# A change to a kernel

A Trainium2 kernel in Tile. Each change is traced through the code before it is run; then its result is given, and at the end why.

## The inputs

From the reference program:

~~~python
D_MODEL = 1024
BATCH = 1
SEQ = 256
DEPTH = 1
MEM_LEN = 256
NSA_HEADS = 8
NSA_GROUPS = 2
NSA_HPG = NSA_HEADS // NSA_GROUPS
NSA_DH = D_MODEL // 16
NSA_WIDTH = NSA_HEADS * NSA_DH
KV_WIDTH = NSA_GROUPS * NSA_DH
CMP_LEN = 32
CMP_STRIDE = 16
SEL_BLOCK = 64
SEL_TOP = 16
WINDOW = 512
NSA_QBLOCK = 64
CONV_WIDTH = D_MODEL // 2
CONV_K = 31
GLA_HEADS = 4
GLA_DK = D_MODEL // 16
GLA_DV = D_MODEL // 8
GLA_RANK = 16
GLA_TAU = 16.0
GLA_CHUNK = 64
REL_BUCKETS = 32
REL_MAX_DIST = 128
XA_HEADS = 4
XA_DH = D_MODEL // XA_HEADS
N_EXPERTS = 32
TOP_K = 4
D_EXPERT = D_MODEL
SWIGLU_ALPHA = 1.702
SWIGLU_LIMIT = 7.0
MOE_BLOCK = 128
N_BRANCH = 3
BRANCH_WIDTH = D_MODEL // 2
DEEPNORM_ALPHA = (2 * DEPTH) ** 0.25
DEEPNORM_BETA = (8 * DEPTH) ** -0.25
IN_SIZES = (NSA_WIDTH, 6 * KV_WIDTH, 3 * NSA_HEADS, 2 * CONV_WIDTH,
            GLA_HEADS * GLA_DK, GLA_HEADS * GLA_DK, GLA_HEADS * GLA_DV, GLA_RANK,
            GLA_HEADS * GLA_DV, N_BRANCH * D_MODEL)
~~~

The reference program's inputs, by name, type and shape:

~~~text
x: float32 [1, 256, 1024]
mem: float32 [1, 256, 1024]
rel_bias: float32 [32, 8]
w_in: float32 [1, 1024, 6952]
cmp_pe: float32 [1, 2, 32, 64]
cmp_w1: float32 [1, 2, 32, 64, 64]
cmp_b1: float32 [1, 2, 64]
cmp_w2: float32 [1, 2, 64, 64]
conv_w: float32 [1, 31, 512]
conv_b: float32 [1, 512]
conv_norm_g: float32 [1, 512]
conv_norm_b: float32 [1, 512]
gla_gate_w: float32 [1, 16, 256]
gla_gate_b: float32 [1, 256]
gla_norm_g: float32 [1, 128]
w_branch: float32 [1, 3, 512, 1024]
w_out: float32 [1, 1024, 1024]
xa_wq: float32 [1, 1024, 1024]
xa_wkv: float32 [1, 1024, 2048]
xa_wo: float32 [1, 1024, 1024]
router_w: float32 [1, 1024, 32]
router_b: float32 [1, 32]
expert_w_gu: float32 [1, 32, 1024, 2048]
expert_b_gu: float32 [1, 32, 2048]
expert_w_down: float32 [1, 32, 1024, 1024]
expert_b_down: float32 [1, 32, 1024]
norm_g: float32 [1, 3, 1024]
norm_b: float32 [1, 3, 1024]
~~~

## The kernel

This version passes the check below. Parts that the changes do not touch are left out, as marked.

~~~python
import math
from contextlib import ExitStack
import numpy as np
import concourse.bass as bass
import concourse.tile as tile
from concourse import mybir
import concourse._compat as _compat
def _warn_once_fixed(msg, *args, **kwargs):
    kwargs.pop("level", None)
_compat.warn_once_per_call_stack = _warn_once_fixed
_compat.log.warn_once_per_call_stack = _warn_once_fixed
try:
    bass.log.warn_once_per_call_stack = _warn_once_fixed
except Exception:
    pass
F32 = mybir.dt.float32
F32R = mybir.dt.float32r
I32 = mybir.dt.int32
U32 = mybir.dt.uint32
AF = mybir.ActivationFunctionType
ALU = mybir.AluOpType
AX = mybir.AxisListType
ENG = mybir.EngineType
PSUM = bass.MemoryType.PSUM
DRAM = bass.MemoryType.DRAM
P = 128
S = 256
D = 1024
E = 32
CAP = 64
ALPHA = 2.0 ** 0.25
NEG = -1.0e30
TAPS = 31
NCMP = 15
R0 = 6
RM = 11
class Front:
    def __init__(self, tc, I, dbg):
        self.tc, self.nc, self.I, self.dbg = tc, tc.nc, I, dbg
    def dump(self, name, ap):
        if self.dbg and name in self.dbg:
            self.nc.sync.dma_start(self.dbg[name], ap)
    def copy(self, out, in_, scale=1.0):
        self.nc.scalar.activation(out, in_, AF.Copy, scale=scale)
    def split(self, h, l, src):
        self.copy(h, src)
        self.nc.vector.tensor_sub(l, src, h.bitcast(F32))
    def transpose(self, out, in_):
        k = in_.shape[0]
        self.nc.tensor.transpose(out, in_, self.ident[0:k, 0:k])
    def bank(self):
        return self.ps_s.tile([P, 512], F32, name="s")
    def wslot(self, w, r0, c0, n, pair=False):
        t = self.ring.tile([P, 4, 512], F32, name="w")
        self.nc.sync.dma_start(t[:, :, :n], w[r0:r0 + 512, c0:c0 + n].rearrange("(j p) c -> p j c", p=P))
        h = self.wsp.tile([P, 4, 512], F32R, name="wh")
        l = self.wsp.tile([P, 4, 512], F32R, name="wl")
        if pair:
            for j in range(4):
                hv, lv = (a[:, j, :].rearrange("p (i g d) -> p i g d", i=4, g=2) for a in (h, l))
                self.split(hv, lv, t[:, j, :].rearrange("p (g i d) -> p i g d", g=2, i=4))
        else:
            self.split(h[:, :, :n], l[:, :, :n], t[:, :, :n])
        return h, l
    def project(self, w, c0, n, outs, x, nslots=2, pair=False):
        nc = self.nc
        xh, xl = x
        nb = 1 + max(o[0] for o in outs)
        banks = []
        for b in range(nb):
            bk = self.ps_b.tile([P, 512], F32, name="big")
            banks.append(bk)
        seen = set()
        for s in range(nslots):
            wh, wl = self.wslot(w, s * 512, c0, n, pair)
            for j in range(4):
                kt = s * 4 + j
                last = kt == nslots * 4 - 1
                for o in outs:
                    b, off = o[0], o[1]
                    if o[2] == 'T':
                        ops = ((o[3](wh, j), xh[:, kt, :]), (o[3](wh, j), xl[:, kt, :]), (o[3](wl, j), xh[:, kt, :]))
                        dst = banks[b][:, off:off + S]
                    else:
                        t = o[4]
                        ts = slice(t * P, t * P + P)
                        a, z = o[3]
                        ops = ((xh[:, kt, ts], wh[:, j, a:z]), (xh[:, kt, ts], wl[:, j, a:z]), (xl[:, kt, ts], wh[:, j, a:z]))
                        dst = banks[b][:, off:off + z - a]
                    for i, (l, r) in enumerate(ops):
                        nc.tensor.matmul(dst, l, r, start=(b not in seen), stop=(last and i == 2), skip_group_check=True)
                        seen.add(b)
        return banks
    @staticmethod
    def col(a):
        return lambda w, j: w[:, j, a:a + P]
    def projT(self, w, c0, x, nslots=2, pair=False):
        return self.project(w, c0, 512, [(m // 2, (m % 2) * S, 'T', self.col(m * P)) for m in range(4)], x, nslots, pair)
    def projN(self, w, c0, x, nslots=2):
        return self.project(w, c0, 512, [(t, 0, 'N', (0, 512), t) for t in range(2)], x, nslots)
    def to_T(self, pool, nat, nk, name, nbufs=None):
        h = pool.tile([P, nk, S], F32R, name=name + "h", bufs=nbufs)
        l = pool.tile([P, nk, S], F32R, name=name + "l", bufs=nbufs)
        for k2 in range(nk // 2):
            b = self.bank()
            for k in range(2):
                for t in range(2):
                    self.transpose(b[:, k * S + t * P:k * S + t * P + P],
                                   nat[:, t, (k2 * 2 + k) * P:(k2 * 2 + k) * P + P])
            v = b[:].rearrange("p (k t) -> p k t", k=2)
            self.split(h[:, 2 * k2:2 * k2 + 2, :], l[:, 2 * k2:2 * k2 + 2, :], v)
        return h, l
    def bcast_rows(self, dst, src):
        n = src.shape[-1]
        self.nc.scalar.dma_start(dst, bass.AP(tensor=src.tensor, offset=src.offset, ap=[[0, P], [1, n]]))
    def consts(self, cst):
        nc, I = self.nc, self.I
        self.ident = cst.tile([P, P], F32, name="ident")
        self.ones = cst.tile([P, P], F32, name="ones")
        nc.vector.memset(self.ones[:], 1.0)
        nc.gpsimd.affine_select(out=self.ident[:], in_=self.ones[:], pattern=[[-1, P]], compare_op=ALU.is_equal,
                                fill=0.0, base=0, channel_multiplier=1)
        self.nhalf = cst.tile([P, 8], F32, name="nhalf")
        nc.vector.memset(self.nhalf[:], -0.5)
    def rpow(self, pool, out, in_, eps, n):
        v = pool.tile([P, 8], F32, name="rp")
        self.nc.vector.tensor_scalar_add(v[:, :n], in_, eps)
        self.nc.gpsimd.tensor_tensor(out=out, in0=v[:, :n], in1=self.nhalf[:, :n], op=ALU.pow)
    def norm(self, pool, r, out, gb):
        nc = self.nc
        st = pool.tile([P, 2, 6], F32, name="st")
        for c in range(2):
            nc.vector.bn_stats(st[:, c, :], r[:, c * 512:c * 512 + 512])
        mv = pool.tile([P, 2], F32, name="mv")
        nc.vector.bn_aggr(mv[:], st[:])
        rs = pool.tile([P, 1], F32, name="rs")
        self.rpow(pool, rs[:], mv[:, 1:2], 1e-5, 1)
        nc.vector.tensor_scalar(out, r, mv[:, 0:1], rs[:, 0:1], op0=ALU.subtract, op1=ALU.mult)
        nc.vector.tensor_mul(out, out, gb[:, 0, :])
        nc.vector.tensor_add(out, out, gb[:, 1, :])
    def rel_table(self, pool):
        nc, I = self.nc, self.I
        rel = pool.tile([33, 8], F32, name="rel")
        nc.vector.memset(rel[:], NEG)
        nc.scalar.dma_start(rel[0:32, :], I['rel_bias'])
        oh = pool.tile([33, 512], F32, name="oh")
        nc.scalar.dma_start(oh[:], I['onehot'])
        q = pool.tile([P, 8, 512], F32, name="relq")
        for h in range(8):
            b = self.bank()
            nc.tensor.matmul(b[:], rel[:, h:h + 1].to_broadcast([33, P]), oh[:], start=True, stop=True)
            if h % 2:
                nc.vector.tensor_copy(q[:, h, :], b[:])
            else:
                self.copy(q[:, h, :], b[:])
        skew = self.dram.tile([P, 8, 512], F32, name="skew")
        nc.scalar.dma_start(skew[:], q[:])
        return skew
    def rel_wide(self, wide, skew):
        d = skew[:]
        self.nc.scalar.dma_start(wide[:], bass.AP(tensor=d.tensor, offset=d.offset + 127,
                                                  ap=[[8 * 512 - 1, P], [512, 8], [1, 384]]))
    def conv_in(self, pool):
        nc, I = self.nc, self.I
        w = I['w_in']
        rows = pool.tile([34, 512], F32, name="crow")
        nc.scalar.dma_start(rows[0:TAPS, :], I['conv_w'])
        nc.scalar.dma_start(rows[31:32, :], I['conv_b'])
        nc.scalar.dma_start(rows[32:33, :], I['conv_norm_g'])
        nc.scalar.dma_start(rows[33:34, :], I['conv_norm_b'])
        self.cp = cp = pool.tile([P, 4, 34], F32, name="cp")
        b = self.bank()
        for m in range(4):
            self.transpose(b[:, m * 34:m * 34 + 34], rows[:, m * P:m * P + P])
        nc.vector.tensor_copy(cp[:], b[:, 0:136].rearrange("p (m k) -> p m k", m=4))
        u = pool.tile([P, 4, 30 + S], F32, name="cu")
        nc.vector.memset(u[:, :, 0:30], 0.0)
        sg = pool.tile([P, 4, S], F32, name="csg")
        gb = self.projT(w, 1816, self.x)
        for i in range(2):
            nc.scalar.activation(sg[:, 2 * i:2 * i + 2, :], gb[i][:].rearrange("p (m t) -> p m t", m=2), AF.Sigmoid)
        ab = self.projT(w, 1304, self.x)
        for i in range(2):
            nc.vector.tensor_mul(u[:, 2 * i:2 * i + 2, 30:], sg[:, 2 * i:2 * i + 2, :],
                                 ab[i][:].rearrange("p (m t) -> p m t", m=2))
        self.cu, self.csg = u, sg
    def conv_out(self, pool, opool):
        nc = self.nc
        u, cp = self.cu, self.cp
        y = pool.tile([P, 4, S], F32, name="cy")
        for m in range(4):
            nc.vector.tensor_scalar(y[:, m, :], u[:, m, 0:S], cp[:, m, 0:1], cp[:, m, 31:32], op0=ALU.mult, op1=ALU.add)
            for k in range(1, TAPS):
                nc.vector.scalar_tensor_tensor(y[:, m, :], u[:, m, k:k + S], cp[:, m, k:k + 1], y[:, m, :],
                                               op0=ALU.mult, op1=ALU.add)
        omean = pool.tile([P, P], F32, name="omean")
        nc.vector.memset(omean[:], 1.0 / 512)
        b = self.bank()
        for m in range(4):
            nc.tensor.matmul(b[:, 0:S], omean[:], y[:, m, :], start=(m == 0), stop=(m == 3))
        nc.vector.tensor_sub(y[:], y[:], b[:, None, 0:S].to_broadcast([P, 4, S]))
        sq = pool.tile([P, 4, S], F32, name="csg")
        nc.scalar.activation(sq[:], y[:], AF.Square)
        b = self.bank()
        for t in range(2):
            for m in range(4):
                nc.tensor.matmul(b[:, t:t + 1], sq[:, m, t * P:t * P + P], omean[:, 0:1], start=(m == 0), stop=(m == 3))
        rs = pool.tile([P, 2], F32, name="crs")
        self.rpow(pool, rs[:], b[:, 0:2], 1e-5, 2)
        b = self.bank()
        for t in range(2):
            nc.tensor.matmul(b[:, t * P:t * P + P], rs[:, t:t + 1].to_broadcast([P, P]), self.ident[:], start=True, stop=True)
        nc.vector.tensor_mul(y[:], y[:], b[:, None, 0:S].to_broadcast([P, 4, S]))
        for m in range(4):
            nc.vector.tensor_scalar(y[:, m, :], y[:, m, :], cp[:, m, 32:33], cp[:, m, 33:34], op0=ALU.mult, op1=ALU.add)
        sg = pool.tile([P, 4, S], F32, name="csg")
        nc.scalar.activation(sg[:], y[:], AF.Sigmoid)
        nc.vector.tensor_mul(y[:], y[:], sg[:])
        h = opool.tile([P, 4, S], F32R, name="boh")
        l = opool.tile([P, 4, S], F32R, name="bol")
        self.split(h[:], l[:], y[:])
        self.dump('conv', y[:])
        return h, l
    def gla_in(self, keep, pool):
        nc, I = self.nc, self.I
        w = I['w_in']
        self.gq = pool.tile([P, 2, S], F32, name="gq")
        self.gk = pool.tile([P, 2, S], F32, name="gk")
# ... lines 229 to 231 left out
        self.gv = pool.tile([P, 2, 512], F32, name="gv")
# ... lines 233 to 235 left out
        gg = pool.tile([P, P], F32, name="gg")
        self.bcast_rows(gg[:], I['gla_norm_g'])
        self.sgr = pool.tile([P, 2, 512], F32, name="sgr")
# ... lines 239 to 244 left out
    def misc_in(self, keep, pool):
        nc, I = self.nc, self.I
        w = I['w_in']
        mw = pool.tile([P, 8, 40], F32, name="mw")
        nc.scalar.dma_start(mw[:, :, 0:16], w[:, 3352:3368].rearrange("(j p) c -> p j c", p=P))
        nc.scalar.dma_start(mw[:, :, 16:40], w[:, 1280:1304].rearrange("(j p) c -> p j c", p=P))
        mh = pool.tile([P, 8, 40], F32R, name="mh")
        ml = pool.tile([P, 8, 40], F32R, name="ml")
# ... lines 253 to 262 left out
        ga = pool.tile([P, 2, 16], F32, name="ga")
        nc.vector.tensor_copy(ga[:], v[:, :, 0:16])
        self.ng = keep.tile([P, 2, 8, 3], F32, name="ng")
# ... lines 266 to 269 left out
        gaT = pool.tile([16, S], F32, name="gaT")
        nc.vector.tensor_copy(gaT[:], b[0:16, 0:S])
        gw = pool.tile([16, S], F32, name="gw")
# ... lines 273 to 276 left out
        z = pool.tile([P, 2, S], F32, name="gz")
        for m in range(2):
            nc.vector.tensor_scalar_add(z[:, m, :], b[:, m * S:m * S + S], self.rowc[:, m:m + 1])
        az = pool.tile([P, 2, S], F32, name="ge")
# ... lines 281 to 284 left out
        self.gB = pool.tile([P, 2, 2, P], F32, name="gB")
# ... lines 286 to 289 left out
    def gla(self, pool, opool):
        nc, I = self.nc, self.I
        lm = pool.tile([P, 6, P], I32, name="lm")
        nc.scalar.dma_start(lm[:], I['levels'])
        at = pool.tile([P, 2, 4, P], F32, name="gat")
        ax = pool.tile([P, 2, 2, P], F32, name="gax")
        nc.vector.memset(at[:], 0.0)
        B = self.gB[:].rearrange("p m t s -> p (m t s)")
        q = self.gq[:].rearrange("p m t -> p (m t)")
        k = self.gk[:].rearrange("p m t -> p (m t)")
        for lev in range(-1, 8):
            if lev < 0:
                L = R = None
            else:
# ... lines 304 to 306 left out
                dd = pool.tile([P, 512], F32, name="gd", bufs=2)
                xx = pool.tile([P, 512], F32, name="gx", bufs=3)
# ... lines 309 to 353 left out
        oc = pool.tile([P, 2, 512], F32, name="goc")
        for t in range(2):
# ... lines 356 to 362 left out
            ss = pool.tile([P, 4], F32, name="gss")
            junk = pool.tile([P, P], F32, name="junk")
# ... lines 365 to 367 left out
            rs = pool.tile([P, 4], F32, name="grs")
# ... lines 369 to 375 left out
    def nsa_in(self, pool):
        nc, I = self.nc, self.I
        w = I['w_in']
        self.nq = pool.tile([P, 4, S], F32, name="nq")
# ... lines 380 to 382 left out
        pe = pool.tile([16, 2, P], F32, name="pe")
# ... lines 384 to 388 left out
        peT = pool.tile([P, 2, 16], F32, name="peT")
# ... lines 390 to 392 left out
        self.nk = pool.tile([P, 2, S], F32, name="nk")
        self.nv = pool.tile([P, 2, 2, P], F32, name="nv")
        blk = pool.tile([P, 2, 16, 2, NCMP], F32, name="blk")
# ... lines 396 to 407 left out
        w1 = self.ring.tile([P, 2, 16, 64], F32, name="w")
        for kv in range(2):
            nc.sync.dma_start(w1[:, kv], I['cmp_w1'][kv].rearrange("(a b) d e -> (b d) a e", b=2))
        w2 = pool.tile([P, 64], F32, name="cw2")
# ... lines 412 to 417 left out
        y = pool.tile([P, 30], F32, name="cmy")
        nc.vector.tensor_scalar_add(y[:], b[:, 0:30], self.rowc[:, 2:3])
        t2 = pool.tile([P, 30], F32, name="cmt")
# ... lines 421 to 433 left out
        self.kc = pool.tile([P, NCMP], F32, name="kc")
        nc.vector.tensor_copy(self.kc[:], b[:, 0:NCMP])
        self.vc = pool.tile([NCMP, P], F32, name="vc")
        nc.vector.tensor_copy(self.vc[:], b2[0:NCMP, 0:P])
    def nsa(self, pool, opool, wide):
        nc = self.nc
        oa = pool.tile([P, 2, 512], F32, name="noa")
        for t in range(2):
            ts = slice(t * P, t * P + P)
            for br in range(3):
                acc = self.bank()
                sums = pool.tile([P, 8], F32, name="nsum")
                for g in range(2):
# ... lines 447 to 451 left out
                    s = pool.tile([P, 4, 16] if br == 0 else [P, 4, S], F32, name="nsc" if br == 0 else "ns", bufs=3)
# ... lines 453 to 462 left out
                    mx = pool.tile([P, 4], F32, name="nmx")
# ... lines 464 to 470 left out
                    for j in range(1 if br == 0 else t + 1):
# ... lines 472 to 475 left out
                        pt = pool.tile([P, 4, P], F32, name="npt", bufs=3)
# ... lines 477 to 486 left out
                cf = pool.tile([P, 8], F32, name="ncf")
# ... lines 488 to 496 left out
                else:
                    tmp = pool.tile([P, 8, 64], F32, name="ntmp")
# ... lines 499 to 502 left out
    def merge(self, pool, merged, br, o, first, last, mh, ml):
        nc, I = self.nc, self.I
        for half in range(2):
            g = pool.tile([P, 4, S], F32, name="mg")
# ... lines 507 to 521 left out
    def out_norm(self, pool, w, o, res, out, gb):
# ... lines 523 to 525 left out
        for c in range(4):
            bk = self.ps_b.tile([P, 512], F32, name="big")
# ... lines 528 to 543 left out
    def mem_kv(self, pool, kT, v):
        nc, I = self.nc, self.I
        mem = self.ring.tile([P, 2, D], F32, name="w")
        nc.sync.dma_start(mem[:], I['mem'].rearrange("(t p) d -> p t d", p=P))
        m = self.to_T(pool, mem, 8, "mem")
        for c in range(2):
            b = self.projT(I['xa_wkv'], c * 512, m)
            for i in range(2):
                self.copy(kT[:, c * 4 + 2 * i:c * 4 + 2 * i + 2, :], b[i][:].rearrange("p (m t) -> p m t", m=2))
        for c in range(2):
            b = self.projN(I['xa_wkv'], D + c * 512, m)
            for t in range(2):
                self.copy(v[:, t, c * 512:c * 512 + 512], b[t][:])
    def xattn(self, pool, x1, kT, v):
        nc, I = self.nc, self.I
        x1T = self.to_T(pool, x1, 8, "xo")
        q = pool.tile([P, 8, S], F32, name="xq")
        for c in range(2):
            b = self.projT(I['xa_wq'], c * 512, x1T)
            for i in range(2):
                self.copy(q[:, c * 4 + 2 * i:c * 4 + 2 * i + 2, :], b[i][:].rearrange("p (m t) -> p m t", m=2), scale=1.0 / 16)
        pt = pool.tile([P, 4, 2, S], F32, name="xpt")
        for t in range(2):
            ts = slice(t * P, t * P + P)
            p = pool.tile([P, 4, S], F32, name="xp", bufs=2)
            mx = pool.tile([P, 4], F32, name="xmx", bufs=2)
            sm = pool.tile([P, 4], F32, name="xsm", bufs=2)
            for h2 in range(2):
                b = self.bank()
                for hh in range(2):
                    h = h2 * 2 + hh
                    for kk in range(2):
                        nc.tensor.matmul(b[:, hh * S:hh * S + S], q[:, 2 * h + kk, ts], kT[:, 2 * h + kk, :],
                                         start=(kk == 0), stop=(kk == 1))
                nc.vector.tensor_reduce(mx[:, 2 * h2:2 * h2 + 2], b[:].rearrange("p (h k) -> p h k", h=2), axis=AX.X,
                                        op=ALU.max, negate=True)
                for hh in range(2):
                    h = h2 * 2 + hh
                    nc.scalar.activation(p[:, h, :], b[:, hh * S:hh * S + S], AF.Exp, bias=mx[:, h:h + 1],
                                         accum_out=sm[:, h:h + 1])
            nc.vector.reciprocal(sm[:], sm[:])
            for h in range(4):
                nc.vector.tensor_scalar_mul(p[:, h, :], p[:, h, :], sm[:, h:h + 1])
            for mt in range(2):
                b = self.bank()
                for h in range(4):
                    self.transpose(b[:, h * P:h * P + P], p[:, h, mt * P:mt * P + P])
                src = b[:].rearrange("p (h q) -> p h q", h=4)
                if mt:
                    self.copy(pt[:, :, mt, ts], src)
                else:
                    nc.vector.tensor_copy(pt[:, :, mt, ts], src)
        oh = pool.tile([P, 8, S], F32R, name="xoh")
        ol = pool.tile([P, 8, S], F32R, name="xol")
        for h in range(4):
            b = self.bank()
            for dt in range(2):
                for mt in range(2):
                    nc.tensor.matmul(b[:, dt * S:dt * S + S], v[:, mt, h * S + dt * P:h * S + dt * P + P], pt[:, h, mt, :],
                                     start=(mt == 0), stop=(mt == 1))
            self.split(oh[:, 2 * h:2 * h + 2, :], ol[:, 2 * h:2 * h + 2, :], b[:].rearrange("p (k t) -> p k t", k=2))
        return oh, ol
class Moe:
    def __init__(self, f, ring_of):
        self.f, self.nc, self.tc, self.I = f, f.nc, f.tc, f.I
        self.ring_of = ring_of
    def route(self, cst, wk, x2):
        nc, I, f = self.nc, self.I, self.f
        rw = wk.tile([P, 8, E], F32, name="rw", bufs=1)
        nc.scalar.dma_start(rw[:], I['router_w'].rearrange("(j p) e -> p j e", p=P))
        rb = wk.tile([P, E], F32, name="rb", bufs=1)
        f.bcast_rows(rb[:], I['router_b'])
        ioe = cst.tile([P, E], F32, name="ioe")
        nc.gpsimd.iota(ioe[:], pattern=[[1, E]], base=0, channel_multiplier=0, allow_small_or_imprecise_dtypes=True)
        tri = wk.tile([P, P], F32, name="tri", bufs=1)
        nc.gpsimd.affine_select(out=tri[:], in_=f.ones[:], pattern=[[1, P]], compare_op=ALU.is_gt, fill=0.0, base=0,
                                channel_multiplier=-1)
        xT = wk.tile([P, 8, S], F32, name="x2T", bufs=1)
        for k2 in range(4):
            b = f.bank()
            for k in range(2):
                for t in range(2):
                    f.transpose(b[:, k * S + t * P:k * S + t * P + P], x2[:, t, (k2 * 2 + k) * P:(k2 * 2 + k) * P + P])
            src = b[:].rearrange("p (k t) -> p k t", k=2)
            if k2 % 2:
                nc.vector.tensor_copy(xT[:, 2 * k2:2 * k2 + 2, :], src)
            else:
                f.copy(xT[:, 2 * k2:2 * k2 + 2, :], src)
        self.G = G = cst.tile([P, 2, E], F32, name="G")
        M = wk.tile([P, 2, E], F32, name="M", bufs=1)
        for t in range(2):
            b = f.bank()
            for kt in range(8):
                nc.tensor.matmul(b[:, 0:E], xT[:, kt, t * P:t * P + P], rw[:, kt, :], start=(kt == 0), stop=(kt == 7))
            lg = wk.tile([P, E], F32, name="lg")
            nc.vector.tensor_add(lg[:], b[:, 0:E], rb[:])
            m8 = wk.tile([P, 8], F32, name="m8")
            nc.vector.max(m8[:], lg[:])
            i8 = wk.tile([P, 8], U32, name="i8")
            nc.vector.max_index(i8[:], m8[:], lg[:])
            fi = wk.tile([P, 4], F32, name="fi")
            nc.vector.tensor_copy(fi[:], i8[:, 0:4])
            nm = wk.tile([P, 1], F32, name="nm")
            nc.vector.tensor_scalar_mul(nm[:], m8[:, 0:1], -1.0)
            ex = wk.tile([P, 4], F32, name="ex")
            sm = wk.tile([P, 1], F32, name="sm")
            nc.scalar.activation(ex[:], m8[:, 0:4], AF.Exp, bias=nm[:, 0:1], accum_out=sm[:])
            nc.vector.reciprocal(sm[:], sm[:])
            nc.vector.tensor_scalar_mul(ex[:], ex[:], sm[:, 0:1])
            for k in range(4):
                if k == 0:
                    nc.vector.tensor_scalar(G[:, t, :], ioe[:], fi[:, 0:1], ex[:, 0:1], op0=ALU.is_equal, op1=ALU.mult)
                    nc.vector.tensor_scalar(M[:, t, :], ioe[:], fi[:, 0:1], None, op0=ALU.is_equal)
                else:
                    tg = wk.tile([P, E], F32, name="tg")
                    nc.vector.tensor_scalar(tg[:], ioe[:], fi[:, k:k + 1], ex[:, k:k + 1], op0=ALU.is_equal, op1=ALU.mult)
                    nc.vector.tensor_add(G[:, t, :], G[:, t, :], tg[:])
                    nc.vector.scalar_tensor_tensor(M[:, t, :], ioe[:], fi[:, k:k + 1], M[:, t, :], op0=ALU.is_equal, op1=ALU.add)
        self.posm = posm = cst.tile([P, 2, E], F32, name="posm")
        b = f.bank()
        nc.tensor.matmul(b[:, 0:E], tri[:], M[:, 0, :], start=True, stop=True)
        nc.tensor.matmul(b[:, E:2 * E], tri[:], M[:, 1, :], start=True, stop=False)
        nc.tensor.matmul(b[:, E:2 * E], f.ones[:], M[:, 0, :], start=False, stop=True)
        nc.tensor.matmul(b[0:1, 2 * E:3 * E], f.ones[:, 0:1], M[:, 0, :], start=True, stop=False)
        nc.tensor.matmul(b[0:1, 2 * E:3 * E], f.ones[:, 0:1], M[:, 1, :], start=False, stop=True)
        nc.vector.tensor_scalar_add(posm[:], b[:, 0:2 * E].rearrange("p (t e) -> p t e", t=2), 1.0)
        nc.vector.tensor_mul(posm[:], posm[:], M[:])
        nc.vector.tensor_scalar_add(posm[:], posm[:], -1.0)
        self.cnt = cst.tile([1, E], I32, name="cnt")
        nc.vector.tensor_copy(self.cnt[:], b[0:1, 2 * E:3 * E])
    def load(self, e):
        W = []
        for k in range(8):
            w = self.ring_of()
            self.nc.sync.dma_start(w[:].rearrange("p a b -> p (a b)"), self.I['expert_w_gu'][e, k * P:k * P + P, :])
            W.append(w[:].rearrange("p a b -> p (a b)"))
        for k in range(4):
            w = self.ring_of()
            self.nc.sync.dma_start(w[:].rearrange("p a b -> p (a b)").rearrange("p (j d) -> p j d", j=2),
                                   self.I['expert_w_down'][e, k * 2 * P:(k + 1) * 2 * P, :].rearrange("(j p) d -> p j d", p=P))
            W.append(w[:].rearrange("p a b -> p (a b)"))
        return W
    def setup(self, cst, wk, pm, y, x2h, x2l):
        nc, I, f = self.nc, self.I, self.f
        self.y, self.wk, self.pm, self.x2h, self.x2l = y, wk, pm, x2h, x2l
        self.io = cst.tile([P, CAP], F32, name="io")
        nc.gpsimd.iota(self.io[:], pattern=[[1, CAP]], base=0, channel_multiplier=0, allow_small_or_imprecise_dtypes=True)
        self.bg = cst.tile([P, 2 * D], F32, name="bg")
        nc.gpsimd.memset(self.bg[:], 0.0)
        nc.scalar.dma_start(self.bg[0:E, :], I['expert_b_gu'])
        bd = wk.tile([P, D], F32, name="bd", bufs=1)
        nc.gpsimd.memset(bd[:], 0.0)
        nc.scalar.dma_start(bd[0:E, :], I['expert_b_down'])
        GT = wk.tile([P, 2, P], F32, name="GT", bufs=1)
        nc.gpsimd.memset(GT[:], 0.0)
        b = pm.tile([P, 512], F32, name="m")
        for t in range(2):
            f.transpose(b[0:E, t * P:t * P + P], self.G[:, t, :])
        nc.vector.tensor_copy(GT[0:E], b[0:E, 0:S].rearrange("p (t q) -> p t q", t=2))
        for t in range(2):
            for c in range(2):
                nc.tensor.matmul(y[:, t, c, :], GT[:, t, :], bd[:, c * 512:c * 512 + 512], start=True, stop=False,
                                 skip_group_check=True)
    def maps(self, e, blk):
        nc, wk = self.nc, self.wk
        pe = wk.tile([P, 2, CAP], F32R, name="pe")
        for t in range(2):
            nc.vector.tensor_scalar(pe[:, t, :], self.io[:], float(CAP * blk), self.posm[:, t, e:e + 1], op0=ALU.add,
                                    op1=ALU.is_equal)
        pf = pe[:].bitcast(F32)
        pg = wk.tile([P, 2, 2, CAP], F32, name="pg")
        for t in range(2):
            nc.vector.tensor_scalar_mul(pg[:, t], pf[:, t, None, :].to_broadcast([P, 2, CAP]), self.G[:, t, e:e + 1])
        return pe, pg
    def gather(self, pe, pg):
        nc, f, wk, pm = self.nc, self.f, self.wk, self.pm
        b = pm.tile([P, 512], F32, name="m")
        for t in range(2):
            f.transpose(b[:, t * P:t * P + P], pg[:, t].rearrange("p a s -> p (a s)"))
        pgT = wk.tile([P, 2, P], F32, name="pgT", bufs=4)
        f.copy(pgT[:], b[:, 0:S].rearrange("p (t q) -> p t q", t=2))
        b = pm.tile([P, 512], F32, name="m")
        for d in range(8):
            ds_ = slice(d * P, d * P + P)
            for i, (x, t) in enumerate(((self.x2h, 0), (self.x2l, 0), (self.x2h, 1), (self.x2l, 1))):
                nc.tensor.matmul(b[:, d * CAP:d * CAP + CAP], x[:, t, ds_], pe[:, t, :], start=(i == 0), stop=(i == 3))
        return pgT, b
    def xT_of(self, b):
        xT = self.wk.tile([P, 8, CAP], F32, name="xT", bufs=4)
        self.nc.vector.tensor_copy(xT[:], b[:].rearrange("p (d s) -> p d s", d=8))
        return xT
    def up(self, e, W, xT):
        nc, f = self.nc, self.f
        gu = self.pgu.tile([P, 2, 512], F32, name="gu")
        for k in range(9):
            for c in range(4):
                h, j = c % 2, c // 2
                cs = slice(c * 512, c * 512 + 512)
                if k == 0:
                    l, r = f.ident[:, e:e + 1].to_broadcast([P, CAP]), self.bg[:, cs]
                else:
                    l, r = xT[:, k - 1, :], W[k - 1][:, cs]
                nc.tensor.matmul(gu[64 * h:64 * h + 64, j, :], l, r, start=(k == 0), stop=(k == 8), skip_group_check=True)
        return gu
    def act(self, gu):
        nc, f, wk, pm = self.nc, self.f, self.wk, self.pm
        gc = wk.tile([P, 512], F32, name="gc")
        nc.vector.tensor_scalar_min(gc[:], gu[:, 0, :], 7.0)
        sg = wk.tile([P, 512], F32, name="sg")
        nc.scalar.activation(sg[:], gc[:], AF.Sigmoid, scale=1.702)
        uc = wk.tile([P, 512], F32, name="uc")
        nc.vector.tensor_scalar(uc[:], gu[:, 1, :], 7.0, -7.0, op0=ALU.min, op1=ALU.max)
        nc.vector.tensor_mul(gc[:], gc[:], sg[:])
        nc.vector.scalar_tensor_tensor(uc[:], uc[:], 1.0, gc[:], op0=ALU.add, op1=ALU.mult)
        b = pm.tile([P, 512], F32, name="m")
        for j in range(4):
            f.transpose(b[:, j * P:j * P + P], uc[:, j * P:j * P + P])
        hT = wk.tile([P, 4, 2, CAP], F32, name="hT")
        nc.vector.tensor_copy(hT[:], b[:].rearrange("p (j h s) -> p j h s", j=4, h=2))
        return hT
    def down(self, e, W, hT, pgT, last):
        nc, f, wk, pm, y = self.nc, self.f, self.wk, self.pm, self.y
        pd = pm.tile([P, 512], F32, name="m")
        for k in range(8):
            h, j = k // 4, k % 4
            for c in range(2):
                nc.tensor.matmul(pd[64 * c:64 * c + 64, :], hT[:, j, h, :],
                                 W[8 + k // 2][:, (k % 2) * D + c * 512:(k % 2) * D + c * 512 + 512],
                                 start=(k == 0), stop=(k == 7), skip_group_check=True)
        ye = wk.tile([P, 512], F32, name="ye")
        f.copy(ye[:], pd[:])
        for t in range(2):
            for c in range(2):
                nc.tensor.matmul(y[:, t, c, :], pgT[64 * c:64 * c + 64, t, :], ye[64 * c:64 * c + 64, :], start=False,
                                 stop=last, skip_group_check=True)
    def block(self, e, blk, W, last):
        pgT, b = self.gather(*self.maps(e, blk))
        self.down(e, W, self.act(self.up(e, W, self.xT_of(b))), pgT, last)
    def run(self, ne=E):
        nc, tc = self.nc, self.tc
        pgT, b = self.gather(*self.maps(0, 0))
        xT = self.xT_of(b)
        for e in range(ne):
            W = self.load(e)
            last = e == ne - 1
            if not last:
                m = self.maps(e + 1, 0)
            gu = self.up(e, W, xT)
            if not last:
                pgT1, b = self.gather(*m)
            hT = self.act(gu)
            if not last:
                xT = self.xT_of(b)
            self.down(e, W, hT, pgT, last)
            if not last:
                pgT = pgT1
            n = nc.values_load(self.cnt[0:1, e:e + 1], engines=[ENG.PE, ENG.Activation, ENG.DVE], min_val=0, max_val=S)
            with tc.If(n > CAP):
                self.block(e, 1, W, last)
                with tc.If(n > 2 * CAP):
                    self.block(e, 2, W, last)
                    self.block(e, 3, W, last)
def hybrid_layer(tc, I, out, dbg=None, stop=None, ne=E):
    nc = tc.nc
    f = Front(tc, I, dbg)
    left, right = "left", "right"
    with ExitStack() as top:
        cst = top.enter_context(tc.tile_pool(name="cst", bufs=1))
        f.ring = top.enter_context(tc.tile_pool(name="ring", bufs=R0, side="right"))
        f.dram = top.enter_context(tc.tile_pool(name="dram", bufs=1, space=DRAM))
        f.consts(cst)
        front = ExitStack()
        f.ps_b = front.enter_context(tc.tile_pool(name="ps_b", bufs=4, space=PSUM))
        f.ps_s = front.enter_context(tc.tile_pool(name="ps_s", bufs=4, space=PSUM))
        f.wsp = front.enter_context(tc.tile_pool(name="wsp", bufs=2))
        mix = ExitStack()
        keep = mix.enter_context(tc.tile_pool(name="keep", bufs=1))
        xn = f.ring.tile([P, 2, D], F32, name="w")
        xv = I['x'].rearrange("(t p) d -> p t d", p=P)
        for t in range(2):
            nc.sync.dma_start(xn[:, t, :], xv[:, t, :])
        f.x = f.to_T(keep, xn, 8, "x")
        rows3 = keep.tile([3, P], F32, name="rows3")
        nc.scalar.dma_start(rows3[0:2, :], I['gla_gate_b'].rearrange("a (m p) -> (a m) p", p=P))
        nc.scalar.dma_start(rows3[2:3, :], I['cmp_b1'].rearrange("k d -> (k d)")[None, :])
        f.rowc = keep.tile([P, 3], F32, name="rowc")
        b = f.bank()
        f.transpose(b[:, 0:3], rows3[:])
        nc.vector.tensor_copy(f.rowc[:], b[:, 0:3])
        with tc.tile_pool(name="relp", bufs=1) as relp:
            skew = f.rel_table(relp)
        outs = mix.enter_context(tc.tile_pool(name="outs", bufs=2))
        conv = ExitStack()
        glap = conv.enter_context(tc.tile_pool(name="glap", bufs=1))
        convp = conv.enter_context(tc.tile_pool(name="convp", bufs=1))
        f.conv_in(convp)
        f.misc_in(keep, glap)
        f.gla_in(keep, glap)
        ob = f.conv_out(convp, outs)
        oc = f.gla(glap, outs)
        conv.close()
        nsap = ExitStack()
        np_ = nsap.enter_context(tc.tile_pool(name="nsap", bufs=1, reuse_waits="tile"))
        wide = np_.tile([P, 8, 384], F32, name="wide")
        f.rel_wide(wide, skew)
        f.nsa_in(np_)
        mgp = nsap.enter_context(tc.tile_pool(name="mgp", bufs=2, reuse_waits="tile"))
        merged = keep.tile([P, 8, S], F32, name="merged")
        f.merge(mgp, merged, 1, ob, True, False, None, None)
        oa = f.nsa(np_, outs, wide)
        f.merge(mgp, merged, 2, oc, False, False, None, None)
        mh = keep.tile([P, 8, S], F32R, name="xh")
        ml = keep.tile([P, 8, S], F32R, name="xl")
        f.merge(mgp, merged, 0, oa, False, True, mh, ml)
        nsap.close()
        x2pool = top.enter_context(tc.tile_pool(name="x2p", bufs=1, side="right", reuse_waits="tile"))
        x2h = x2pool.tile([P, 2, D], F32R, name="x2h")
        x2l = x2pool.tile([P, 2, D], F32R, name="x2l")
        x1p = ExitStack()
        x1 = x1p.enter_context(tc.tile_pool(name="x1p", bufs=1, side="right", reuse_waits="tile")).tile([P, 2, D], F32, name="x1")
        with tc.tile_pool(name="resp", bufs=1, reuse_waits="tile") as rp:
            gb = rp.tile([P, 2, D], F32, name="gb")
            f.bcast_rows(gb[:, 0, :], I['norm_g'][0:1, :])
            f.bcast_rows(gb[:, 1, :], I['norm_b'][0:1, :])
            res = rp.tile([P, 2, D], F32, name="res")
            nc.scalar.dma_start(res[:], xv)
            f.out_norm(rp, I['w_out'], (mh, ml), res, x1, gb)
        f.dump('x1', x1[:])
        mix.close()
        xa = ExitStack()
        xap = xa.enter_context(tc.tile_pool(name="xap", bufs=1, reuse_waits="tile"))
        kT = xap.tile([P, 8, S], F32, name="kT")
        v = xap.tile([P, 2, D], F32, name="v")
        f.mem_kv(xap, kT, v)
        o = f.xattn(xap, x1, kT, v)
        gb = xap.tile([P, 2, D], F32, name="xgb")
        f.bcast_rows(gb[:, 0, :], I['norm_g'][1:2, :])
        f.bcast_rows(gb[:, 1, :], I['norm_b'][1:2, :])
        x2 = xap.tile([P, 2, D], F32, name="x2")
        f.out_norm(xap, I['xa_wo'], o, x1, x2, gb)
        f.dump('x2', x2[:])
        for t in range(2):
            f.split(x2h[:, t, :], x2l[:, t, :], x2[:, t, :])
        seq = [0]
        moe = Moe(f, None)
        with tc.tile_pool(name="rtp", bufs=2, reuse_waits="tile") as rtp:
            moe.route(cst, rtp, x2)
        xa.close()
        x1p.close()
        front.close()
        mo = ExitStack()
        mcst = mo.enter_context(tc.tile_pool(name="mcst", bufs=1, reuse_waits="tile"))
        wk = mo.enter_context(tc.tile_pool(name="wk", bufs=2, reuse_waits="tile"))
        moe.pgu = mo.enter_context(tc.tile_pool(name="pgu", bufs=1, space=PSUM))
        pm = mo.enter_context(tc.tile_pool(name="pm", bufs=2, space=PSUM))
        yp = mo.enter_context(tc.tile_pool(name="yp", bufs=1, space=PSUM))
        y = yp.tile([P, 2, 2, 512], F32, name="y")
        with tc.tile_pool(name="stp", bufs=1, reuse_waits="tile") as stp:
            moe.setup(mcst, stp, pm, y, x2h, x2l)
        moe.wk = wk
        rm = ExitStack()
        rmp = rm.enter_context(tc.tile_pool(name="rmp", bufs=RM, reuse_waits="tile"))
        def ring_of():
            i = seq[0] % (R0 + RM)
            seq[0] += 1
            if i < R0:
                w = f.ring.tile([P, 4, 512], F32, name="w")
            else:
                w = rmp.tile([P, 4, 512], F32, name="w2")
            return w
        moe.ring_of = ring_of
        with tc.manual_schedule():
            moe.run(ne)
        rm.close()
        with tc.tile_pool(name="fin", bufs=2, reuse_waits="tile") as fp:
            gb = fp.tile([P, 2, D], F32, name="fgb", bufs=1)
            f.bcast_rows(gb[:, 0, :], I['norm_g'][2:3, :])
            f.bcast_rows(gb[:, 1, :], I['norm_b'][2:3, :])
            for t in range(2):
                r = fp.tile([P, D], F32, name="fr")
                o = fp.tile([P, D], F32, name="fo")
                for c in range(2):
                    cs = slice(c * 512, c * 512 + 512)
                    nc.vector.scalar_tensor_tensor(r[:, cs], x2h[:, t, cs].bitcast(F32), ALPHA, y[:, t, c, :],
                                                   op0=ALU.mult, op1=ALU.add)
                    nc.vector.scalar_tensor_tensor(r[:, cs], x2l[:, t, cs].bitcast(F32), ALPHA, r[:, cs],
                                                   op0=ALU.mult, op1=ALU.add)
                f.norm(fp, r[:], o[:], gb)
                nc.sync.dma_start(out[t * P:t * P + P, :], o[:])
        mo.close()
_INS = ['x', 'mem', 'rel_bias', 'w_in', 'cmp_pe', 'cmp_w1', 'cmp_b1', 'cmp_w2', 'conv_w', 'conv_b', 'conv_norm_g',
        'conv_norm_b', 'gla_gate_w', 'gla_gate_b', 'gla_norm_g', 'w_branch', 'w_out', 'xa_wq', 'xa_wkv', 'xa_wo',
        'router_w', 'router_b', 'expert_w_gu', 'expert_b_gu', 'expert_w_down', 'expert_b_down', 'norm_g', 'norm_b']
_ROWS = {'conv_b', 'conv_norm_g', 'conv_norm_b', 'gla_gate_b', 'gla_norm_g', 'router_b'}
def _constants():
    m = np.arange(512)
    dist = 255 - m
    n = np.maximum(dist, 0)
    ratio = np.log(np.maximum(n, 1).astype(np.float32) / np.float32(16)) / np.float32(math.log(8))
    large = 16 + (ratio * np.float32(16)).astype(np.int32)
    bucket = np.where(n < 16, n, np.minimum(large, 31))
    bucket = np.where(dist < 0, 32, bucket)
    onehot = (np.arange(33)[:, None] == bucket[None, :]).astype(np.float32)
    s, t = np.arange(P)[:, None], np.arange(P)[None, :]
    levels = [s == t]
    for lev in range(5):
        w = 1 << lev
        levels.append((s // (2 * w) == t // (2 * w)) & (s % (2 * w) < w) & (t % (2 * w) >= w))
    levels = np.ascontiguousarray(np.stack(levels, 1).astype(np.int32))
    return {'onehot': onehot, 'levels': levels}
def _arrays(inputs):
    arrays = {}
    for name in _INS:
        a = np.ascontiguousarray(inputs[name])
        if name != 'rel_bias':
            a = a[0]
        if name in _ROWS:
            a = a[None, :]
        arrays[name] = np.ascontiguousarray(a)
    arrays.update(_constants())
    return arrays
def kernel(**inputs):
# ... lines 966 to 970 left out
    for name, a in _arrays(inputs).items():
        arrays[f"in_{name}_dram"] = a
        aps[name] = nc.dram_tensor(f"in_{name}_dram", a.shape, mybir.dt.from_np(a.dtype), kind="ExternalInput").ap()
    out = nc.dram_tensor("out_0_dram", (1, S, D), F32, kind="ExternalOutput").ap()
# ... lines 975 to 979 left out
~~~

## The check

Each version is built for the chip and then run in the instruction-level simulator with its race detector on. The run must end, and the outputs must be finite and agree with the reference within bounds. A version can fail by a data race, a semaphore race, a deadlock, NaN or inf, wrong values, a read of memory that it has not written, or a refusal by the build. The simulator fills memory that was never written with NaN and refuses most reads of bytes that still belong to an earlier tile. Tile gives a tile its slot at its first write; tiles of one tag take their slots in the order in which the code first writes them, while other ready work may be reordered; a deadlock over slots is found when the kernel is built.

## Change 1, to the kernel above

~~~diff
--- before.py
+++ after.py
@@ -33,7 +33,7 @@
 TAPS = 31
 NCMP = 15
 R0 = 6
-RM = 11
+RM = 12
 class Front:
     def __init__(self, tc, I, dbg):
         self.tc, self.nc, self.I, self.dbg = tc, tc.nc, I, dbg
@@ -729,7 +729,7 @@
                 nc.tensor.matmul(b[:, d * CAP:d * CAP + CAP], x[:, t, ds_], pe[:, t, :], start=(i == 0), stop=(i == 3))
         return pgT, b
     def xT_of(self, b):
-        xT = self.wk.tile([P, 8, CAP], F32, name="xT", bufs=4)
+        xT = self.wk.tile([P, 8, CAP], F32, name="xT", bufs=2)
         self.nc.vector.tensor_copy(xT[:], b[:].rearrange("p (d s) -> p d s", d=8))
         return xT
     def up(self, e, W, xT):
~~~

### Trace

1. The diff, hunk by hunk.
- `RM` 11 to 12: touches `rmp` (`bufs=RM`, tag "w2", [128,4,512] fp32, 8 KiB per partition per slot) and the modulus `R0 + RM` in `ring_of`, 17 to 18.
- `xT_of`: tag "xT" in `wk`, [128,8,64] fp32, 2 KiB per slot, `bufs` 4 to 2. PSUM pools are untouched.

2. Does the SBUF still fit in the MoE phase? `rmp` grows by 8192 bytes and "xT" shrinks by 4096, net +4096 bytes per partition. The live pools, in bytes per partition:
- `cst`: ident 512, ones 512, nhalf 32, ioe 128, G 256, posm 256, cnt 128 = 1824.
- `ring`: 6 × 8192 = 49152.
- `x2p`: 2 × 8192 = 16384.
- `mcst`: io 256, bg 8192 = 8448.
- `wk`: pe 2×512, pg 2×1024, pgT 4×1024, xT 2×2048, gc, sg, uc, hT, ye each 2×2048 = 1024+2048+4096+4096+20480 = 31744.
- `rmp`: 12 × 8192 = 98304.

Sum: 1824+49152+16384+8448+31744+98304 = 205856. The Trainium skill, "SBUF — State Buffer", gives 224 KiB active less a 16 KiB descriptor scratch, about 208 KiB = 212992. That leaves about 7,000 bytes. `stp` closes before `rmp` opens, and `xa`, `x1p`, `front` close earlier. The space fits on that figure.

3. Ring indices. `load` takes 12 tiles per expert, with `i = seq[0] % 18`.
- e=0: i 0..5 from `ring`, 6..11 from `rmp`.
- e=1: i 12..17 from `rmp`, then 0..5 from `ring`.
- e=2: seq 24..35, i 6..17, all 12 from `rmp`; `bufs=12` holds exactly these.
- e=3 repeats e=0; e=31 has 31 mod 3 = 1, the e=1 pattern.

No expert asks more than 6 of "w" or 12 of "w2". The `ring` tiles of e=1 wait for the release of e=0's W[0..5], whose readers are `up(0)` and the conditional `block` of e=0; those need nothing from load(1), which is issued only to `nc.sync`. The ring forms no cycle.

4. Lifetimes of "xT" on the main path. Before the loop, `xT = self.xT_of(b)` writes X0. In trip e: `gu = self.up(e, W, xT)` reads X_e, then `xT = self.xT_of(b)` writes X_{e+1}, which is read only by `up` in trip e+1. At e=0, X1 takes the second slot; X0 has `up(0)` as its last reader. So far two slots are enough.

5. The conditional blocks sit between the write of X_{e+1} and its read. `with tc.If(n > CAP): self.block(e, 1, W, last)` calls `self.up(e, W, self.xT_of(b))`, writing B1 while X_{e+1} is held. At e=0: X1 holds one slot, B1 takes the slot of X0, whose readers precede the If. Two are live, which fits.

6. The nested `with tc.If(n > 2 * CAP)` writes B2, then B3. X1 is still held, so B2 needs the slot of B1, and B3 the slot of B2. Does B2's write wait on something that comes after it? B1's last reader is the k=8 matmul of `up` in block 1, which is before the nested If in program order. B3's `tensor_copy` on DVE waits for `up` of block 2, which needs B2, W and `gu`; all are earlier in program order. With release at the last reader, the one free slot turns over without a cycle.

7. Is a tile written inside an If released before that If ends? If B1 were held until the outer If closes, B2 would find no slot. The Trainium skill does not say. The printed code bears on it: `self.pgu.tile([P, 2, 512], F32, name="gu")` comes from a pool with `bufs=1`, and blocks 1, 2 and 3 each write a new "gu", so a slot freed in the outer If is taken in the nested one, and again inside it. `hT`, `ye`, `pe` (2 slots) and "m" turn over likewise. The difference is that X_{e+1} is carried across the If unread, as pgT1 is; "pgT" keeps 4 slots, one carried plus three. That sizing hints at caution, but the single-slot "gu" shows that in-branch reuse works with one free slot.

8. Middle and last trips. At e=15, X16 is written before the If, needing the slot of X15 or of e=14's B3; X15 is read out by `up(15)`, B3 ended in the previous If, so one is free. At e=31 `last` is true, no X32 is written, and the blocks have both slots. Every "xT" is fully written by `tensor_copy(xT[:], ...)` before any read, so no stale bytes are read.

9. Weighing. Space leaves about 7,000 bytes by the skill's figure, the ring holds each expert's 12 tiles, and "xT" peaks at two live tiles. The riskiest new access is B2's write in the nested If into B1's slot while X_{e+1} is carried; it is closed by B1's last reader, `nc.tensor.matmul(gu[64 * h:64 * h + 64, j, :], l, r, ...)` in block 1, preceding the nested If. The residual risks are a build-time slot deadlock there, then a space refusal. The forecast is a pass.

Verdict before the run: it passes the check (chance of passing: 66 in 100).

### Result

The version deadlocked.

~~~text
DeadlockException: Deadlock detected!
Tile xT_4517 (needed by I-4472, BassTileConditionalBlock from kernel.py::801) is waiting for a slot of tag 'xT' (without tag= or offset=, a tile's tag is its name) of pool 'wk' (bufs=2); only 1 of that tag's slots is held (by xT_4435), but this control-flow block can't start until as many are free as its body uses.
Tile w_4849 (needed by I-4850, InstDMACopy from kernel.py::678) is waiting for a slot of tag 'w' (without tag= or offset=, a tile's tag is its name) of pool 'ring' (bufs=6); all of that tag's slots are held by w_4315, w_4317, w_4319, w_4321, w_4323, w_4325.
If the tiles on a line above must be live at the same time, raise bufs= for their tag or give some of them another tag.
  line 975, in kernel: with _tile.TileContext(nc) as tc:
~~~

## Trying a fix

The first line names tag 'xT' of 'wk' with `bufs=2`: xT_4435 holds one slot, yet the conditional block I-4472 cannot start until as many are free as its body uses. `xT = self.xT_of(b)` writes the next expert's tile before `tc.If(n > CAP)`, and `up` reads it only in the next trip. The body writes three 'xT' tiles, so its need, evidently both slots, never clears; the cut from 4 to 2 set this off. Step 7 asked about this but missed the reservation at entry. The six 'w' tiles in the second line are likely this expert's weights, kept for the stuck block. The blocks need a tag that nothing carried occupies. One slot per tag serves, as for "gu", and keeps the cut's 4096 bytes; 'pgT' already has 1 + 3 slots.

~~~diff
--- before.py
+++ after.py
@@ -729,6 +729,6 @@
                 nc.tensor.matmul(b[:, d * CAP:d * CAP + CAP], x[:, t, ds_], pe[:, t, :], start=(i == 0), stop=(i == 3))
         return pgT, b
-    def xT_of(self, b):
-        xT = self.wk.tile([P, 8, CAP], F32, name="xT", bufs=2)
+    def xT_of(self, b, name="xT"):
+        xT = self.wk.tile([P, 8, CAP], F32, name=name, bufs=1)
         self.nc.vector.tensor_copy(xT[:], b[:].rearrange("p (d s) -> p d s", d=8))
         return xT
@@ -779,5 +779,5 @@
     def block(self, e, blk, W, last):
         pgT, b = self.gather(*self.maps(e, blk))
-        self.down(e, W, self.act(self.up(e, W, self.xT_of(b))), pgT, last)
+        self.down(e, W, self.act(self.up(e, W, self.xT_of(b, "xTb"))), pgT, last)
     def run(self, ne=E):
         nc, tc = self.nc, self.tc
~~~

The carried tile alone uses "xT"; its next write follows `up(e, W, xT)`, the last reader, so one slot suffices. Inside the If, "xTb" starts free, and each block's `up` finishes its reads before the next block writes, just as "gu" turns over. Both tags total 4096 bytes, so the sum stays 205856 of about 212,800. The remaining risks are a space refusal or a fault in the 12-slot "w2" ring that the deadlock hid; a pass is likely. Chance of passing: 86 in 100.

The patched version passed the check.

The pass confirms that the conditional block can start once the carried tile has its own tag, and that the 12-slot "w2" ring fits; the patched version was not run on a chip. The patch cures the fault and keeps the change's 4096 bytes for these tiles. It gives up the second "xT" slot, so no such tile can be written while another of its tag is still read. Neither `bufs=1` was tested alone. The try's "The blocks need a tag that nothing carried occupies" is too strong: the message also offers a higher `bufs`, and the kernel before the change passed with `bufs=4` on one shared tag. With `RM` at 12 that would make 209952 bytes in all, and it was not tried.

## Why change 1 failed

The deciding rule comes from the message, here for tag 'xT': this control-flow block can't start until as many of that tag's slots are free as its body uses. Before the change, `bufs=4` covered one carried tile and three blocks. "gu" lives with one slot because none is held across the If; how the claim is capped at `bufs` is inferred, not stated.

On a chip. The build stops while the instructions are being ordered, so no program exists and nothing reaches a chip.

The trace in hindsight. Step 7 asked the right question and closed it wrongly: "the single-slot "gu" shows that in-branch reuse works with one free slot". It assumed that slots being granted tile by tile inside an If is enough, with no count of free slots before the block can start. "gu" is no parallel: its whole tag is free at entry, while "xT" enters with one of two held. The printed code showed this: of the tags of `wk` written inside the If, only "xT" and "pgT" carry a tile across it, and in the kernel before the change only they have `bufs=4`. Step 7 noticed that count for "pgT" and dismissed it as caution. Step 5's "Two are live, which fits", step 6's "turns over without a cycle" and step 9's closing of B2's write by B1's last reader rest on the same assumption. Step 8's "one is free" concerns the write of X16 before the If, and it holds. The sums of step 2 and the indices of step 3 recount correctly. In the patched version the reasoning from "gu" does apply, because "xTb" too has nothing held at entry.

To carry over. When lowering `bufs` of a tag whose tiles are written inside a `tc.If` body, count the tiles of that tag still held when the If starts that its body does not use, because something after it reads them, and check that the remaining slots cover what the whole body, nested Ifs included, uses, capped at `bufs`; or give the body a tag of its own. A tag with nothing carried across the If is no evidence for one that carries a tile.
